# A change to a kernel

A Trainium2 kernel in Tile for eight cores. Each change is traced through the code before it is run; then its result is given, and at the end why.

## The inputs

From the reference program:

~~~python
D_MODEL = 1024
BATCH = 1
SEQ = 2048
DEPTH = 2
DEC_BATCH = 1
DEC_SEQ = 512
PAST_LEN = 128
GLA_HEADS = 4
GLA_DK = 128
GLA_DV = 128
GLA_KW = GLA_HEADS * GLA_DK
GLA_WIDTH = GLA_HEADS * GLA_DV
GLA_RANK = 16
GLA_TAU = 16.0
GLA_CHUNK = 64
SWA_HEADS = 8
SWA_KV_HEADS = 2
SWA_GROUP = SWA_HEADS // SWA_KV_HEADS
SWA_HD = 64
SWA_WIDTH = SWA_HEADS * SWA_HD
SWA_KVW = SWA_KV_HEADS * SWA_HD
WINDOW = 128
BLOCK = 128
REL_BUCKETS = 32
REL_MAX_DIST = 128
CONV_WIDTH = D_MODEL
CONV_K = 3
DN_ALPHA = (2 * DEPTH) ** 0.25
DN_BETA = (8 * DEPTH) ** -0.25
LN_EPS = 1e-5
NORM_EPS = 1e-6
N_EVEN = (DEPTH + 1) // 2
N_ODD = DEPTH // 2
EVEN_SPLITS = (GLA_KW, GLA_KW, GLA_WIDTH, GLA_WIDTH, 2 * GLA_RANK, SWA_WIDTH, SWA_KVW, SWA_KVW, SWA_WIDTH)
EVEN_IN = sum(EVEN_SPLITS)
EVEN_MIX = GLA_WIDTH + SWA_WIDTH
ODD_IN = 4 * CONV_WIDTH
kernel_name = "hybrid_gla_swa_shortconv_encoder"
_drawn_inputs = setup_float32
def setup_float32(seed: int = 0) -> dict:
    key = jax.random.key(0)
    ks = jax.random.split(key, 20)
    nrm = lambda k, shape, s: jax.random.normal(k, shape, jnp.float32) * s
    return {
        "x_prompt": nrm(ks[0], (BATCH, SEQ, D_MODEL), 1.0),
        "x_sample": nrm(ks[1], (DEC_BATCH, DEC_SEQ, D_MODEL), 1.0),
        "w_in_even": nrm(ks[2], (N_EVEN, D_MODEL, EVEN_IN), D_MODEL ** -0.5),
        "gla_w_up_fwd": nrm(ks[3], (N_EVEN, GLA_RANK, GLA_KW), GLA_RANK ** -0.5),
        "gla_b_fwd": nrm(ks[4], (N_EVEN, GLA_KW), 0.01),
        "gla_w_up_bwd": nrm(ks[5], (N_EVEN, GLA_RANK, GLA_KW), GLA_RANK ** -0.5),
        "gla_b_bwd": nrm(ks[6], (N_EVEN, GLA_KW), 0.01),
        "gla_norm_g": 1.0 + nrm(ks[7], (N_EVEN, GLA_DV), 0.01),
        "swa_sink": nrm(ks[8], (N_EVEN, SWA_HEADS), 0.5),
        "rel_bias": nrm(ks[9], (REL_BUCKETS, SWA_HEADS), 0.5),
        "w_out_even": nrm(ks[10], (N_EVEN, EVEN_MIX, D_MODEL), EVEN_MIX ** -0.5 * DN_BETA),
        "w_in_odd": nrm(ks[11], (N_ODD, D_MODEL, ODD_IN), D_MODEL ** -0.5),
        "conv_w": nrm(ks[12], (N_ODD, CONV_K, CONV_WIDTH), CONV_K ** -0.5),
        "w_out_odd": nrm(ks[13], (N_ODD, CONV_WIDTH, D_MODEL), CONV_WIDTH ** -0.5 * DN_BETA),
        "ln_g": 1.0 + nrm(ks[14], (DEPTH, D_MODEL), 0.01),
        "ln_b": nrm(ks[15], (DEPTH, D_MODEL), 0.01),
    }
def setup_float32(seed=0):
    import zlib
    import numpy as np
    out = dict(_drawn_inputs(seed))
    spreads = {}
    factors = {'gla_w_up_fwd': 4.976,
     'gla_b_fwd': 26.457,
     'gla_w_up_bwd': 4.897,
     'gla_b_bwd': 24.829,
     'gla_norm_g': 27.114,
     'swa_sink': 64.0,
     'rel_bias': 7.166,
     'ln_g': 3.842,
     'ln_b': 3.696}
    for name, (base, spread) in spreads.items():
        noise = np.random.default_rng([zlib.crc32(name.encode()), seed]).standard_normal(out[name].shape)
        drawn = base * np.exp(spread * noise) if base else spread * noise
        out[name] = jnp.asarray(drawn.astype(out[name].dtype))
    for name, factor in factors.items():
        out[name] = (out[name] * factor).astype(out[name].dtype)
    return out
def setup_inputs():
    return {k: jnp.asarray(v).astype(jnp.bfloat16) for k, v in setup_float32(0).items()}
~~~

## The kernel

This version passes the check below. Parts that the changes do not touch are left out, as marked.

~~~python
import math
import numpy as np
from concourse import bass, mybir
from concourse.libnrt import (
    PhysicalAddress,
    get_dma_mask_from_physical,
    logical_to_physical_core_id,
)
from concourse.kernels.custom_comms.operand import DstId, remote_transfer
BF = mybir.dt.bfloat16
F32 = mybir.dt.float32
AF = mybir.ActivationFunctionType
ALU = mybir.AluOpType
AX = mybir.AxisListType
POOL = mybir.EngineType.Pool
SP = mybir.EngineType.SP
NEG = -30000.0
SILU_SET = "silu_and_others"
RT2 = math.sqrt(2.0)
def input_shard_spec():
    return {"x_prompt": (None, "core_a", None), "x_sample": (None, "core_a", None)}
def _np_bf16():
    import ml_dtypes
    return ml_dtypes.bfloat16
def _bucket_onehot():
    m = np.arange(512)
# ... lines 27 to 35 left out
    for i in range(512):
        if n[i] <= 128:
            oh[bucket[i], i] = 1.0
        else:
            oh[32, i] = 1.0
    return oh
def _const_bf():
    p = np.arange(128)
    ident = np.eye(128)
    flip = np.eye(128)[::-1]
    t, i = p[:, None], p[None, :]
    mf = np.where((t > 63) & (t <= i), 1.0, 0.0) - np.where((t > i) & (t <= 63), 1.0, 0.0)
    mb = np.where((t >= i) & (t < 64), 1.0, 0.0) - np.where((t >= 64) & (t < i), 1.0, 0.0)
    hv = np.stack([p < 64, p >= 64], 1).astype(np.float64)
    ones = np.full((128, 128), 1.0 / 128)
    return np.concatenate(
        [ident, flip, -mf / 16, -mb / 16, -hv / 16, ones, _bucket_onehot()], 1
    ).astype(np.float32)
C_ID, C_FL, C_MF, C_MB, C_HV, C_ON, C_OH = 0, 128, 256, 384, 512, 514, 642
C_END = 642 + 512
def kernel(tc, ins, outs):
    nc = tc.nc
    bfnp = _np_bf16()
    cst_d = nc.inline_tensor(_const_bf().astype(bfnp), name="cst_tab")
    msk = np.where(np.arange(128)[:, None] > np.arange(128)[None, :], 1, 0)
    msk_d = nc.inline_tensor(np.tile(msk, (1, 4)).astype(np.uint8), name="mask_tab")
    pen = np.zeros((8, 2), np.float32)
# ... lines 63 to 65 left out
    tdram = nc.dram_tensor("tdram", [2, 512], BF)
    ph = {}
    def core_id(arm, r):
        key = (arm.node_id_4 & 1, arm.logical - arm.logical % 8 + r)
        if key not in ph:
            ph[key] = logical_to_physical_core_id(key[1], key[0], trn_type="TRN2")
        return ph[key]
    def sends(arm, cc, items):
        me = arm.pa.phys
        order = sorted(range(len(items)), key=lambda k: bin(get_dma_mask_from_physical(me, core_id(arm, items[k][0]))).count("1"))
        taken, out = 0, [None] * len(items)
        for k in order:
            r, src, dst, sem, n = items[k]
            pd = core_id(arm, r)
            free = get_dma_mask_from_physical(me, pd) & ~taken
# ... lines 81 to 85 left out
            out[k] = remote_transfer(
# ... lines 87 to 89 left out
                src=src,
                dst=dst,
            )
        cc.remote_dma_fused(out)
    from contextlib import ExitStack
    top = ExitStack()
    with top:
        cpool = top.enter_context(tc.sbuf_pool(name="consts", bufs=1))
        psA = top.enter_context(tc.psum_pool(name="psA", bufs=4))
        psT = top.enter_context(tc.psum_pool(name="psT", bufs=2))
        psS = top.enter_context(tc.psum_pool(name="psS", bufs=2))
        pid = nc.sync.partition_id()
        hh = pid % 4
        cst = cpool.tile([128, C_END], BF, name="cst")
        ident = cst[:, C_ID : C_ID + 128]
        mask = cpool.tile([128, 512], mybir.dt.uint8, name="mask")
        pent = cpool.tile([128, 2], F32, name="pent")
        wo = cpool.tile([128, 8, 1024], BF, name="wo")
        wi1 = cpool.tile([128, 4, 8, 512], BF, name="wi1")
        lnT = cpool.tile([128, 2, 8], BF, name="lnT")
        lnTf = cpool.tile([128, 2, 8], F32, name="lnTf")
        cw = cpool.tile([128, 3, 8], BF, name="cw")
        cwf = cpool.tile([128, 3, 8], F32, name="cwf")
        RY = cpool.tile([128, 8, 320], BF, name="RY")
        RF = cpool.tile([128, 2, 128], BF, name="RF")
        RG = cpool.tile([128, 2, 128], BF, name="RG")
        RH = cpool.tile([64, 2, 128], BF, name="RH")
        RV = cpool.tile([128, 2, 64], BF, name="RV")
        xo = cpool.tile([128, 3, 1024], BF, name="xo")
        xT1 = cpool.tile([128, 8, 324], BF, name="xT1")
        x1 = xo
        RE = cpool.tile([128, 2, 16], BF, name="RE")
        RJ = cpool.tile([128, 16], BF, name="RJ")
        epst = cpool.tile([128, 1], F32, name="epst")
        nc.gpsimd.memset(epst[:], 1e-6)
        lnsc = cpool.tile([128, 1], F32, name="lnsc")
        nc.gpsimd.memset(lnsc[:], math.log(128.0 ** -0.5))
        mhalf = cpool.tile([128, 1], F32, name="mhalf")
# ... lines 128 to 130 left out
        def after(inst, names):
            for nm in names:
                tc.add_manual_dep(
                    inst.ins, nm,
                    mybir.DependencyInfo(mybir.DependencyClass.NoSync, mybir.DependencyReason.DATA),
                    reason="activation table order",
                )
        def evac(out, in_, scale=None, eng=None):
            if eng is None:
                acts["n"] += 1
                eng = "a" if acts["n"] % 2 else "v"
            if eng == "a":
                if scale is None:
                    nc.scalar.activation(out, in_, AF.Copy)
                else:
                    nc.scalar.activation(out, in_, AF.Copy, scale=scale)
            else:
                if scale is None:
                    nc.vector.tensor_copy(out, in_)
                else:
                    nc.vector.tensor_scalar_mul(out, in_, scale)
        l0 = ExitStack()
        bpool = l0.enter_context(tc.sbuf_pool(name="attn", bufs=1))
        wk = l0.enter_context(tc.sbuf_pool(name="work", bufs=3))
        pa_ = ExitStack()
        apool = pa_.enter_context(tc.sbuf_pool(name="proj", bufs=1, side="right"))
        xp_ = ExitStack()
        xpool = xp_.enter_context(tc.sbuf_pool(name="xtok", bufs=8))
        wA = apool.tile([128, 8, 6, 128], BF, name="wA")
        wV = apool.tile([128, 8, 192], BF, name="wV")
        wup = bpool.tile([128, 256], BF, name="wup")
        rb = bpool.tile([128, 2], BF, name="rb")
        snk = bpool.tile([128, 2], BF, name="snk")
        snf = bpool.tile([128, 2], F32, name="snf")
        ng = bpool.tile([128, 1], BF, name="ng")
        ngf = bpool.tile([128, 1], F32, name="ngf")
        W = ins["w_in_even"][0]
        def wcols(off, n):
            return W[:, bass.ds(off, n)].rearrange("(k p) c -> p k c", p=128)
        XP, XS = ins["x_prompt"][0], ins["x_sample"][0]
        xg = [xpool.tile([128, 1024], BF, name="xg") for _ in range(10)]
        nc.gpsimd.memset(wA[:, :, 0, 96:128], 0.0)
        nc.gpsimd.memset(wup[:], 0.0)
        nc.gpsimd.memset(rb[:], 0.0)
        nc.gpsimd.memset(rb[32:64, :], NEG)
        def xload(t, e):
            src = XP[128 * t : 128 * t + 128, :] if t < 8 else XS[128 * (t - 8) : 128 * (t - 8) + 128, :]
            e.dma_start(out=xg[t][:], in_=src)
# ... lines 179 to 191 left out
        WI = ins["w_in_odd"][0].rearrange("(k p) (b f c) -> f b p k c", p=128, b=4, c=512)
        ldma.close()
        pid_g = nc.gpsimd.partition_id()
        hg = pid_g % 4
        q_ = nc.gpsimd
        q_.dma_start(out=rb[0:32, :], in_=ins["rel_bias"][:, bass.ds(hg * 2, 2)])
        q_.dma_start(out=wup[64:80, 0:128], in_=ins["gla_w_up_fwd"][0][:, bass.ds(hg * 128, 128)])
        q_.dma_start(out=wup[80:96, 128:256], in_=ins["gla_w_up_bwd"][0][:, bass.ds(hg * 128, 128)])
        q_.dma_start(out=wup[96:97, 0:128], in_=ins["gla_b_fwd"][:, bass.ds(hg * 128, 128)])
        q_.dma_start(out=wup[96:97, 128:256], in_=ins["gla_b_bwd"][:, bass.ds(hg * 128, 128)])
        q_.dma_start(out=snk[:], in_=ins["swa_sink"][0, bass.ds(hg * 2, 2)].partition_broadcast(128))
        q_.dma_start(out=pent[:], in_=pen_d[bass.ds(pid_g, 1), :].flatten().partition_broadcast(128))
        q_.dma_start(out=ng[:], in_=ins["gla_norm_g"][0].rearrange("(p o) -> p o", o=1))
        q_.dma_start(out=mask[:], in_=msk_d[:])
        nc.gpsimd.tensor_scalar(snf[:], snk[:], -1.0, None, ALU.mult)
        nc.gpsimd.tensor_scalar(ngf[:], ng[:], 0.5, None, ALU.mult)
        brev = bpool.tile([128, 2, 384], BF, name="brev")
        bias = bpool.tile([128, 2, 3, 384], BF, name="bias")
        def make_bias1():
            T2 = bpool.tile([2, 512], BF, name="T2")
            pt = psS.tile([128, 512], F32, name="sm", tag="sm")
            nc.tensor.matmul(pt[0:2, :], lhsT=rb[:, :], rhs=cst[:, C_OH : C_OH + 512], start=True, stop=True)
            nc.vector.tensor_scalar_mul(T2[:], pt[0:2, :], -1.0)
            nc.sync.dma_start(out=tdram[:], in_=T2[:])
            nc.sync.dma_start(out=wA[:, :, 5, :], in_=wcols(hh * 128 + 2848, 128))
            for a in range(2):
                nc.sync.dma_start(out=brev[:, a, :], in_=bass.AP(tdram, a * 512, [[1, 128], [1, 384]]))
            nc.sync.dma_start(out=wA[:, :, 2, :], in_=wcols(hh * 128, 128))
            nc.sync.dma_start(out=wA[:, :, 3, :], in_=wcols(hh * 128 + 512, 128))
            nc.sync.dma_start(out=wA[:, :, 4, :], in_=wcols(hh * 128 + 1536, 128))
        def make_bias2():
            for a in range(2):
                pb = psS.tile([128, 512], F32, name="sm", tag="sm")
                nc.tensor.matmul(pb[:, 0:384], lhsT=cst[:, C_FL : C_FL + 128], rhs=brev[:, a, :], start=True, stop=True)
                evac(bias[:, a, 0, :], pb[:, 0:384], eng="a" if a else "v")
                nc.gpsimd.tensor_scalar(bias[:, a, 1, 0:128], bias[:, a, 0, 0:128], pent[:, 0:1], None, ALU.add)
                nc.gpsimd.tensor_copy(bias[:, a, 1, 128:384], bias[:, a, 0, 128:384])
            for a in range(2):
                nc.gpsimd.tensor_copy(bias[:, a, 2, 0:256], bias[:, a, 0, 0:256])
                nc.gpsimd.tensor_scalar(bias[:, a, 2, 256:384], bias[:, a, 0, 256:384], pent[:, 1:2], None, ALU.add)
        xT = apool.tile([128, 8, 1280], BF, name="xT")
        kgd = bpool.tile([128, 14, 128], BF, name="kgd")
        sq = [bpool.tile([128, 1280], BF, name=f"sq{a}") for a in range(2)]
        sqf = bpool.tile([128, 1280], BF, name="sqf")
        vG = bpool.tile([128, 10, 128], BF, name="vG")
        vS = bpool.tile([128, 12, 192], BF, name="vS")
        zG = bpool.tile([128, 1280], BF, name="zG")
        zS = bpool.tile([128, 1280], BF, name="zS")
# ... lines 240 to 250 left out
        def proj(w, g, n):
            p = psA.tile([128, 512], F32, name="mm", tag="mm")
            for k in range(8):
                nc.tensor.matmul(
                    p[:, 0:n], lhsT=wA[:, k, w, :], rhs=xT[:, k, g * 512 : g * 512 + n],
                    start=(k == 0), stop=(k == 7),
                )
            return p
        spl = bpool.tile([128, 10, 256], BF, name="spl")
        chunk_k = [1, 2, 3, 4, 5, 6, 7, 8, 11, 12]
        lact = ExitStack()
        lact.enter_context(tc.manual_schedule(engines={mybir.EngineType.Activation, mybir.EngineType.PE, SP}))
        def xtr(t):
            if t % 2:
                tp = psS.tile([128, 1024], BF, name="tpx", tag="sm")
            else:
                tp = psT.tile([128, 1024], BF, name="tp", tag="tp")
            for k in range(8):
                nc.tensor.transpose(tp[:, k * 128 : k * 128 + 128], xg[t][:, k * 128 : k * 128 + 128], ident)
            tpv = tp[:].rearrange("p (k c) -> p k c", k=8)
            evac(xT[:, 0:4, t * 128 : t * 128 + 128], tpv[:, 0:4, :], eng="v")
            evac(xT[:, 4:8, t * 128 : t * 128 + 128], tpv[:, 4:8, :], eng="a")
        def kgd_proj(g):
            p = proj(0, g, 512 if g < 2 else 256)
            if g < 2:
                c0 = 1 + 4 * g
                evac(kgd[0:96, c0 : c0 + 4, :], p[0:96, :].rearrange("p (c t) -> p c t", t=128), eng="v")
            else:
                evac(kgd[0:96, 11:13, :], p[0:96, 0:256].rearrange("p (c t) -> p c t", t=128), eng="v")
        gn = (512, 512, 256)
        def z_proj(w, zt, g):
            n = gn[g]
            p = proj(w, g, n)
            ez = wk2.tile([128, 512], F32, name="ez", bufs=1)
            exps.append(nc.scalar.activation(ez[:, 0:n], p[:, 0:n], AF.Tanh, scale=0.5).ins.name)
            nc.vector.scalar_tensor_tensor(
                out=zt[:, g * 512 : g * 512 + n], in0=ez[:, 0:n], scalar=1.0, in1=p[:, 0:n],
                op0=ALU.add, op1=ALU.mult,
            )
        hs = bpool.tile([128, 10, 4], F32, name="hs")
        X = bpool.tile([128, 2, 12], F32, name="X")
        XD = bpool.tile([128, 2, 12], F32, name="XD")
        XW = bpool.tile([128, 2, 12], F32, name="XW")
        def chunk_decays():
            hs_p = psS.tile([128, 512], F32, name="sm", tag="sm")
            for c in range(10):
                for d in range(2):
                    o = c * 4 + d * 2
                    nc.tensor.matmul(
                        hs_p[:, o : o + 2], lhsT=spl[:, c, d * 128 : d * 128 + 128], rhs=cst[:, C_HV : C_HV + 2],
                        start=True, stop=True,
                    )
            nc.vector.tensor_copy(hs[:], hs_p[:, 0:40].rearrange("p (c x) -> p c x", x=4))
            for c0, n, e0 in ((0, 8, 0), (8, 2, 9)):
                for d in range(2):
                    lo, hi = 2 * d, 2 * d + 1
                    nc.gpsimd.tensor_copy(X[:, d, e0 : e0 + 1], hs[:, c0, lo : lo + 1])
                    nc.gpsimd.tensor_add(X[:, d, e0 + 1 : e0 + n], hs[:, c0 : c0 + n - 1, hi], hs[:, c0 + 1 : c0 + n, lo])
                    nc.gpsimd.tensor_copy(X[:, d, e0 + n : e0 + n + 1], hs[:, c0 + n - 1, hi : hi + 1])
            exps.append(nc.scalar.activation(XD[:], X[:], AF.Exp).ins.name)
        def prefix_decays():
            for c0, n, e0 in ((0, 8, 0), (8, 2, 9)):
                nc.gpsimd.tensor_copy(XW[:, 0, e0 : e0 + 1], XD[:, 0, e0 : e0 + 1])
                for e in range(e0 + 1, e0 + n):
                    nc.gpsimd.tensor_mul(XW[:, 0, e : e + 1], XW[:, 0, e - 1 : e], XD[:, 0, e : e + 1])
                nc.gpsimd.tensor_copy(XW[:, 1, e0 + n : e0 + n + 1], XD[:, 1, e0 + n : e0 + n + 1])
                for e in range(e0 + n - 1, e0, -1):
                    nc.gpsimd.tensor_mul(XW[:, 1, e : e + 1], XW[:, 1, e + 1 : e + 2], XD[:, 1, e : e + 1])
        wz = bpool.tile([128, 512], BF, name="wz")
        nc.vector.memset(wz[:], 0.0)
        pw = psA.tile([128, 512], F32, name="mm", tag="mm")
        for _ in range(6):
            nc.tensor.matmul(pw[:], lhsT=wz[:, 0:128], rhs=wz[:], start=True, stop=True)
        for t in range(4):
            xtr(t)
        kgd_proj(0)
        def gates(c2):
            p = psA.tile([128, 512], F32, name="mm", tag="mm")
            for j in range(2):
                nc.tensor.matmul(
                    p[:, j * 256 : j * 256 + 256], lhsT=kgd[:, chunk_k[2 * c2 + j], :], rhs=wup[:],
                    start=True, stop=True,
                )
            nc.scalar.activation(
                spl[:, 2 * c2 : 2 * c2 + 2, :], p[:].rearrange("p (c d) -> p c d", c=2), AF.Softplus, scale=-1.0
            )
        for t in range(4, 8):
            xtr(t)
# ... lines 339 to 347 left out
        for g in range(3):
            n = gn[g]
            o = g * 512
            p = proj(1, g, n)
            evac(sq[0][0:64, o : o + n], p[0:64, 0:n], scale=-0.125, eng="v")
            evac(sqf[64:128, o : o + n], p[64:128, 0:n], scale=-0.125, eng="a")
            nc.sync.dma_start(out=sq[1][0:64, o : o + n], in_=sqf[64:128, o : o + n])
            if g == 0:
# ... lines 356 to 373 left out
        def v_proj(ti):
            p = psA.tile([128, 512], F32, name="mm", tag="mm")
            for k in range(8):
                nc.tensor.matmul(
                    p[:, 0:192], lhsT=xT[:, k, ti * 128 : ti * 128 + 128], rhs=wV[:, k, :],
                    start=(k == 0), stop=(k == 7),
                )
            evac(vG[:, ti, :], p[:, 0:128], eng="a")
            evac(vS[:, ti, 64:128], p[:, 128:192], eng="v")
        xp_.close()
        lr = ExitStack()
        dpool = lr.enter_context(tc.sbuf_pool(name="late", bufs=1, reuse_waits="tile"))
        wk2 = lr.enter_context(tc.sbuf_pool(name="work2", bufs=2, reuse_waits="tile"))
        SF = dpool.tile([128, 2, 128], BF, name="SF")
        SG = dpool.tile([128, 2, 128], BF, name="SG")
        YG = bpool.tile([128, 4, 320], BF, name="YG")
        YS = bpool.tile([128, 4, 320], BF, name="YS")
        qd = [bpool.tile([128, 1280], BF, name=f"qd{d}") for d in range(2)]
        kd = [bpool.tile([128, 1280], BF, name=f"kd{d}") for d in range(2)]
        Sx = [bpool.tile([128, 385], F32, name=f"Sx{i}") for i in range(4)]
# ... lines 394 to 396 left out
        BO = (1, 2, 3, 4, 5, 6, 0, 7, 8, 9)
        def swa_a(u):
# ... lines 399 to 404 left out
            pS = psA.tile([128, 512], F32, name="mm", tag="mm")
            nc.tensor.matmul(
                pS[:, 0:384], lhsT=sq[a][:, b * 128 : b * 128 + 128],
                rhs=kgd[:, kc : kc + 3, :].rearrange("p c t -> p (c t)"), start=True, stop=True,
            )
            S = Sx[u % 4]
            mx = wk.tile([128, 1], F32, name="mx")
            nc.vector.tensor_tensor_reduce(
                out=S[:, 0:384], in0=pS[:, 0:384], in1=bias[:, a, var, :], scale=1.0,
                scalar=snf[:, a : a + 1], op0=ALU.add, op1=ALU.min, accum_out=mx[:],
            )
            swa_st[u] = [S, mx]
        def swa_b(u):
            S, mx = swa_st[u]
            P = wk.tile([128, 385], BF, name="P", bufs=4)
            den = wk.tile([128, 1], F32, name="den")
            exps.append(nc.scalar.activation(P[:], S[:], AF.Exp, bias=mx[:], scale=-1.0, accum_out=den[:]).ins.name)
            rd = wk.tile([128, 1], F32, name="rd")
            nc.vector.reciprocal(rd[:], den[:])
            dg = wk.tile([128, 128], BF, name="dg", bufs=4)
            nc.vector.tensor_scalar_mul(dg[:], ident, rd[:])
            swa_st[u] = [P, dg]
        def swa_c(u):
            P, dg = swa_st[u]
            tp = psT.tile([128, 512], F32, name="tpf", tag="tp")
            for j in range(3):
                nc.tensor.matmul(
                    tp[:, j * 128 : j * 128 + 128], lhsT=P[:, j * 128 : j * 128 + 128], rhs=dg[:],
                    start=True, stop=True,
                )
            PT = wk.tile([128, 384], BF, name="PT", bufs=6)
            evac(PT[:], tp[:, 0:384], eng="a")
            swa_st[u] = PT
        def swa_d(bi):
# ... lines 439 to 442 left out
            po = psS.tile([128, 512], F32, name="sm", tag="sm")
            m = 0
            for a in range(2):
                for j in range(3):
# ... lines 447 to 451 left out
                    lo = 64 if a == 0 else 0
                    nc.tensor.matmul(
                        po[:, 0:128], lhsT=vS[:, vt, lo : lo + 128], rhs=swa_st[2 * bi + a][:, j * 128 : j * 128 + 128],
                        start=(m == 0), stop=(m == 5),
                    )
                    m += 1
            if seq == 0:
                nc.vector.scalar_tensor_tensor(
                    out=YS[:, b // 2, (b % 2) * 128 : (b % 2) * 128 + 128], in0=po[:, 0:128], scalar=0.5,
                    in1=zS[:, b * 128 : b * 128 + 128], op0=ALU.mult, op1=ALU.mult,
                )
            else:
                nc.vector.scalar_tensor_tensor(
                    out=YS[:, 2 * bl : 2 * bl + 2, 256:320], in0=po[:, 0:128].rearrange("p (d t) -> p d t", d=2),
                    scalar=0.5, in1=zS[:, b * 128 : b * 128 + 128].rearrange("p (d t) -> p d t", d=2),
                    op0=ALU.mult, op1=ALU.mult,
                )
        def swa_step(i):
            if i < 20:
                swa_a(i)
            if 0 <= i - 1 < 20:
                swa_b(i - 1)
            if 0 <= i - 3 < 20:
                swa_c(i - 3)
            if i - 5 >= 0 and (i - 5) % 2 == 1 and i - 5 < 20:
                swa_d((i - 5) // 2)
# ... lines 478 to 482 left out
        def dexp(g):
            n = gn[g]
            o = g * 512
            for d in range(2):
                p = psA.tile([128, 512], F32, name="mm", tag="mm")
                for j in range(n // 128):
                    nc.tensor.matmul(
                        p[:, j * 128 : j * 128 + 128], lhsT=spl[:, g * 4 + j, d * 128 : d * 128 + 128],
                        rhs=cst[:, C_MF + 128 * d : C_MF + 128 * d + 128], start=True, stop=True,
                    )
                exps.append(nc.scalar.activation(kd[d][:, o : o + n], p[:, 0:n], AF.Exp, scale=-1.0).ins.name)
                exps.append(nc.scalar.activation(qd[d][:, o : o + n], p[:, 0:n], AF.Exp, bias=lnsc[:]).ins.name)
        def gproj(w, t_, g):
            n = gn[g]
            o = g * 512
            p = proj(w, g, n)
            for d in range(2):
                nc.vector.scalar_tensor_tensor(
                    out=t_[d][:, o : o + n], in0=t_[d][:, o : o + n], scalar=1e30, in1=p[:, 0:n],
                    op0=ALU.min, op1=ALU.mult,
                )
        kt_ = [dpool.tile([128, 10, 128], BF, name=f"kt{d}") for d in range(2)]
        def ktrans(g, d):
            tp = psT.tile([128, 1024], BF, name="tp", tag="tp")
            n = 4 if g < 2 else 2
            for j in range(n):
                c = g * 4 + j
                nc.tensor.transpose(tp[:, j * 128 : j * 128 + 128], kd[d][:, c * 128 : c * 128 + 128], ident)
            evac(kt_[d][:, g * 4 : g * 4 + n, :], tp[:, 0 : n * 128].rearrange("p (c t) -> p c t", t=128), eng="v" if d else "a")
        U = [dpool.tile([128, 10, 128], BF, name=f"U{d}") for d in range(2)]
        def chain(step):
            for d in range(2):
                for q_, (c0, n, e0) in enumerate(((0, 8, 0), (8, 2, 9))):
                    if step >= n:
                        continue
                    c = c0 + step if d == 0 else c0 + n - 1 - step
                    p = psS.tile([128, 512], F32, name="sm", tag="sm")
                    first = step == 0
                    if not first:
                        nc.tensor.matmul(p[:, 0:128], lhsT=ident, rhs=U[d][:, c, :], start=True, stop=False)
                    nc.tensor.matmul(p[:, 0:128], lhsT=kt_[d][:, c, :], rhs=vG[:, c, :], start=first, stop=True)
                    last = step == n - 1
                    e = e0 + (c - c0) + 1 if d == 0 else e0 + (c - c0)
                    if last:
                        dst = (SF if d == 0 else SG)[:, q_, :]
                    else:
                        dst = U[d][:, c + 1 if d == 0 else c - 1, :]
                    if d == 0:
                        nc.vector.tensor_scalar_mul(dst, p[:, 0:128], XD[:, d, e : e + 1])
                    else:
                        nc.scalar.activation(dst, p[:, 0:128], AF.Copy, scale=XD[:, d, e : e + 1])
        Pm = dpool.tile([128, 1280], BF, name="Pm")
        qw = [dpool.tile([128, 1280], BF, name=f"qw{d}") for d in range(2)]
        def qweight(c):
            for d in range(2):
                if c < 8:
                    e = c if d == 0 else c + 1
                else:
                    e = 9 + c - 8 if d == 0 else 9 + c - 8 + 1
                (nc.vector if d else nc.gpsimd).tensor_scalar(
                    qw[d][:, c * 128 : c * 128 + 128], qd[d][:, c * 128 : c * 128 + 128], XW[:, d, e : e + 1], None, ALU.mult
                )
        def score(g):
            nch = 4 if g < 2 else 2
            n = nch * 128
            o = g * 512
            pf = psA.tile([128, 512], F32, name="mm", tag="mm")
            pb = psA.tile([128, 512], F32, name="mm", tag="mm")
            for d, p in ((0, pf), (1, pb)):
                for j in range(nch):
                    c = (o // 128 + j) * 128
                    nc.tensor.matmul(
                        p[:, j * 128 : j * 128 + 128], lhsT=kd[d][:, c : c + 128], rhs=qd[d][:, c : c + 128],
                        start=True, stop=True,
                    )
            nc.scalar.activation(Pm[:, o : o + n], pf[:, 0:n], AF.Copy)
            nc.vector.copy_predicated(Pm[:, o : o + n], mask[:, 0:n], pb[:, 0:n])
        def qproj(g):
            gproj(2, qd, g)
            for c in range(4 * g, 4 * g + gn[g] // 128):
                qweight(c)
        def kproj(g):
            gproj(3, kd, g)
        def kt2(g):
            ktrans(g, 0)
            ktrans(g, 1)
        def send_states():
            for arm in tc.SwitchCoreId([POOL], n=256):
                r = arm.logical % 8
                if r < 4:
                    sends(arm, cc, [(r ^ 4, SF[:], RF[:], semS, 8)])
                else:
                    sends(arm, cc, [(r ^ 4, SG[:], RG[:], semS, 8)])
        def send_edges():
            for arm in tc.SwitchCoreId([POOL], n=256):
                r = arm.logical % 8
                ka, kb, va, vb = (8, 12, 7, 9) if r < 4 else (1, 11, 0, 8)
                sends(
                    arm, cc,
                    [(r ^ 4, kgd[0:64, c, :], RH[:, i, :], semH, 2) for i, c in enumerate((ka, kb))]
                    + [(r ^ 4, vS[:, c, 64:128], RV[:, i, :], semH, 2) for i, c in enumerate((va, vb))],
                )
            cc.wait_inc(semH, 8, acquire=[RH[:], RV[:]])
            for q_, cs in ((0, (0, 9)), (1, (10, 13))):
                for c in cs:
                    nc.gpsimd.tensor_copy(kgd[0:64, c, :], RH[:, q_, :])
            nc.gpsimd.tensor_copy(vS[:, 10:12, 64:128], RV[:])
        fill = [(0.8, v_proj, 0), (0.6, dexp, 0), (0.8, v_proj, 7), (0.8, v_proj, 8), (0.8, v_proj, 9), (0.0, send_edges)]
        fill += [(0.8, v_proj, 1), (0.8, v_proj, 2), (2.1, z_proj, 5, zS, 0), (0.6, dexp, 1)]
        fill += [(0.8, v_proj, t) for t in range(3, 7)]
        fill += [(2.1, kproj, 0), (0.6, kt2, 0), (0.4, dexp, 2), (2.1, kproj, 1), (2.1, z_proj, 5, zS, 1)]
        fill += [(0.6, kt2, 1), (1.0, kproj, 2), (0.4, kt2, 2)]
        fill += [(0.4, chain, 0), (2.1, qproj, 0), (0.4, chain, 1), (1.0, z_proj, 5, zS, 2), (0.4, chain, 2)]
        fill += [(0.6, score, 0), (0.4, chain, 3), (2.1, z_proj, 4, zG, 0), (0.4, chain, 4), (2.1, qproj, 1)]
        fill += [(0.4, chain, 5), (0.6, score, 1), (0.4, chain, 6), (2.1, z_proj, 4, zG, 1), (0.4, chain, 7), (0.0, send_states)]
        fill += [(1.0, z_proj, 4, zG, 2), (1.0, qproj, 2), (0.3, score, 2)]
        total = sum(f[0] for f in fill)
        st, acc = 0, 0.0
        for w_, fn, *args in fill:
            fn(*args)
            acc += w_
            while st < 26 * acc / (total - 2.0) - 0.5 and st < 26:
                swa_step(st)
                st += 1
        pa_.close()
        w2pool = top.enter_context(tc.sbuf_pool(name="w2", bufs=1, side="right", reuse_waits="tile"))
        wi2 = w2pool.tile([128, 4, 8, 512], BF, name="wi2")
        lnb = w2pool.tile([128, 4, 1024], BF, name="lnb")
        cc.wait_inc(semS, 8, acquire=[RF[:], RG[:]])
        while st < 26:
            swa_step(st)
            st += 1
        for arm in tc.SwitchCoreId([POOL], n=256):
            r = arm.logical % 8
# ... lines 617 to 620 left out
        for g in range(3):
# ... lines 622 to 624 left out
            p = psT.tile([128, 512], F32, name="go", tag="tp")
            for j in range(nch):
                c = g * 4 + j
                sl = slice(j * 128, j * 128 + 128)
                cs = slice(c * 128, c * 128 + 128)
                nc.tensor.matmul(p[:, sl], lhsT=vG[:, c, :], rhs=Pm[:, cs], start=(j == 0), stop=False)
                if c not in (0, 8):
                    nc.tensor.matmul(p[:, sl], lhsT=U[0][:, c, :], rhs=qd[0][:, cs], start=False, stop=False)
                if c not in (7, 9):
                    nc.tensor.matmul(p[:, sl], lhsT=U[1][:, c, :], rhs=qd[1][:, cs], start=False, stop=False)
            sq_ = 0 if g < 2 else 1
            nc.tensor.matmul(p[:, 0:n], lhsT=RF[:, sq_, :], rhs=qw[0][:, o : o + n], start=False, stop=False)
            nc.tensor.matmul(p[:, 0:n], lhsT=RG[:, sq_, :], rhs=qw[1][:, o : o + n], start=False, stop=True)
            ob = wk2.tile([128, 512], BF, name="ob", bufs=1)
            sqr = wk2.tile([128, 512], BF, name="sqr", bufs=1)
            nc.scalar.activation(sqr[:, 0:n], p[:, 0:n], AF.Square)
            nc.vector.scalar_tensor_tensor(
                out=ob[:, 0:n], in0=p[:, 0:n], scalar=ngf[:], in1=zG[:, o : o + n], op0=ALU.mult, op1=ALU.mult
            )
            pv = psS.tile([128, 512], F32, name="sm", tag="sm")
            nc.tensor.matmul(pv[:, 0:n], lhsT=cst[:, C_ON : C_ON + 128], rhs=sqr[:, 0:n], start=True, stop=True)
            rs = wk2.tile([128, 512], BF, name="rs", bufs=1)
            ls = wk2.tile([128, 512], F32, name="ls", bufs=1)
            after(nc.scalar.activation(ls[:, 0:n], pv[:, 0:n], AF.Ln, bias=epst[:]), [pre.ins.name])
            nc.scalar.activation(rs[:, 0:n], ls[:, 0:n], AF.Exp, scale=-0.5)
            if g < 2:
                nc.vector.tensor_mul(
# ... lines 652 to 667 left out
        def l0_mm(t, m, ro, ks):
            for i in range(2):
                if (t, i) not in l0sum:
                    if t < 2:
                        l0sum[t, i] = psA.tile([128, 512], F32, name="mm", tag="mm")
                    else:
                        l0sum[t, i] = psS.tile([128, 512], F32, name="sm", tag="sm")
                for k in ks:
                    nc.tensor.matmul(
                        l0sum[t, i][0:m, :], lhsT=RY[:, k, ro : ro + m], rhs=wo[:, k, i * 512 : i * 512 + 512],
                        start=(k == 4), stop=(k == 3),
                    )
# ... lines 680 to 693 left out
        wo1 = ep.tile([128, 8, 1024], BF, name="wo1")
        nc.gpsimd.tensor_copy(wo1[0:1, 0, 0:1], RY[0:1, 0, 0:1])
        nc.sync.dma_start(out=wo1[:], in_=ins["w_out_odd"][0].rearrange("(k p) c -> p k c", p=128))
        OB = [ep.tile([128, 8, 1024], BF, name="OB0"), wo, ep.tile([128, 4, 1024], BF, name="OB2")]
# ... lines 698 to 700 left out
        nrm0 = [ep.tile([128, 1024], BF, name=f"nrm{t}") for t in range(3)]
        def stats(t, m, psums, res, table):
            r = lw.tile([128, 1024], F32, name="r")
            sm = lw.tile([128, 2], F32, name="sm")
            ss2 = lw.tile([128, 2], F32, name="ss2")
            rsq = lw.tile([128, 512], BF, name="rsq", bufs=1)
            for i in range(2):
                h = slice(i * 512, i * 512 + 512)
                nc.vector.scalar_tensor_tensor(
                    out=r[0:m, h], in0=res[0:m, t, h], scalar=RT2,
                    in1=psums[i][0:m, :], op0=ALU.mult, op1=ALU.add, accum_out=sm[0:m, i : i + 1],
                )
                nc.scalar.activation(rsq[0:m, :], r[0:m, h], AF.Square, accum_out=ss2[0:m, i : i + 1])
            vb = lw.tile([128, 1], F32, name="vb")
            nc.vector.tensor_scalar(vb[0:m, :], ss2[0:m, 0:1], 1.0 / 1024, 1e-5, ALU.mult, ALU.add)
            mv = lw.tile([128, 1], F32, name="mv")
            nc.vector.tensor_scalar(mv[0:m, :], sm[0:m, 0:1], sm[0:m, 1:2], 1.0 / 1024, ALU.add, ALU.mult)
            ve = lw.tile([128, 1], F32, name="ve")
            nc.vector.scalar_tensor_tensor(
                out=ve[0:m, :], in0=mv[0:m, :], scalar=mv[0:m, :], in1=vb[0:m, :], op0=ALU.mult, op1=ALU.subtract,
                reverse1=True,
            )
            rstd = lw.tile([128, 1], F32, name="rstd")
            if table:
                lv = lw.tile([128, 1], F32, name="lv")
                i0 = nc.scalar.activation(lv[0:m, :], ss2[0:m, 1:2], AF.Ln, scale=1.0 / 1024, bias=ve[0:m, :])
                after(i0, table)
                i1 = nc.scalar.activation(rstd[0:m, :], lv[0:m, :], AF.Exp, scale=-0.5)
                lnexp.append(i1.ins.name)
            else:
                v2 = lw.tile([128, 1], F32, name="v2")
                nc.vector.scalar_tensor_tensor(
                    out=v2[0:m, :], in0=ss2[0:m, 1:2], scalar=1.0 / 1024, in1=ve[0:m, :], op0=ALU.mult, op1=ALU.add,
                )
                nc.gpsimd.tensor_tensor(rstd[0:m, :], v2[0:m, :], mhalf[0:m, :], ALU.pow)
            return r, mv, rstd
        lnexp = []
        for t, m, ro, xc in tiles:
# ... lines 739 to 741 left out
            r, mv, rstd = stats(t, m, ps, xo, [pre.ins.name])
            nc.vector.tensor_scalar(n[0:m, :], r[0:m, :], mv[0:m, 0:1], rstd[0:m, :], ALU.subtract, ALU.mult)
            tp = psT.tile([128, 1024], BF, name="tp", tag="tp")
            for k in range(8):
                nc.tensor.transpose(tp[:, k * 128 : k * 128 + m], n[0:m, k * 128 : k * 128 + 128], cst[0:m, C_ID : C_ID + m])
            for k in range(8):
                if t == 1 and k % 2:
                    nc.scalar.activation(
                        xT1[:, k, xc : xc + m], tp[:, k * 128 : k * 128 + m], AF.Identity,
                        scale=lnTf[:, 0, k : k + 1], bias=lnTf[:, 1, k : k + 1],
                    )
                else:
# ... lines 754 to 763 left out
        def proj1(f, b_, c0, c1, pool=psA, tag="mm"):
            w = wi1 if f < 4 else wi2
            p = pool.tile([128, 512], F32, name=tag, tag=tag)
            for k in range(8):
                nc.tensor.matmul(
                    p[:, 0 : c1 - c0], lhsT=w[:, b_, k, (f % 4) * 128 : (f % 4) * 128 + 128], rhs=xT1[:, k, c0:c1], start=(k == 0), stop=(k == 7)
                )
            return p
# ... lines 772 to 776 left out
        tb = ep.tile([128, 8, 324], BF, name="tb")
        te = ep.tile([128, 2, 2, 8], BF, name="te")
        gg = ep.tile([128, 8, 324], BF, name="gg")
        cv = ep.tile([128, 8, 324], BF, name="cv")
        for c0, c1 in ((0, 129), (129, 324)):
          n = c1 - c0
          for f in range(8):
            pc = proj1(f, 1, c0, c1)
            cg = lw.tile([128, 324], BF, name="cg")
# ... lines 786 to 790 left out
            a = lw.tile([128, 322], BF, name="ca")
            nc.scalar.activation(a[:], tb[:, f, 0:322], AF.Copy, scale=cwf[:, 0, f : f + 1])
            b2 = lw.tile([128, 322], BF, name="cb")
# ... lines 794 to 800 left out
        for e, (c0, c1) in enumerate(((1, 259), (256, 322))):
# ... lines 802 to 814 left out
        def out_tile(t, m, xc):
            ps = []
            for i in range(2):
                p = psT.tile([128, 512], F32, name="ot", tag="tp")
                for k in range(8):
                    nc.tensor.matmul(
                        p[0:m, :], lhsT=gg[:, k, xc : xc + m], rhs=wo1[:, k, i * 512 : i * 512 + 512],
                        start=(k == 0), stop=(k == 7),
                    )
                ps.append(p)
            return stats(t, m, ps, x1, [pre3.ins.name] if t == 2 else None)
        def out_apply(t, m, r, mv, rstd):
            last = t == 2
            nb = lw.tile([128, 1], F32, name="nb")
            nc.vector.tensor_scalar(nb[0:m, :], mv[0:m, :], rstd[0:m, :], -1.0, ALU.mult, ALU.mult)
            y = lw.tile([128, 1024], BF, name="y")
            yo = ep.tile([128, 1024], BF, name=f"yo{t}")
# ... lines 832 to 877 left out
        ew = ep.tile([128, 2, 2, 8], F32, name="ew")
        for e, (w_, c0, c1) in enumerate(((0, 1, 259), (2, 256, 322))):
# ... lines 880 to 882 left out
        for blk, (c0, c1) in enumerate(((1, 129), (129, 257), (259, 323))):
            n = c1 - c0
            per = 512 // n
            def bank_proj(f, b_, banks):
                if f % per == 0:
                    banks.append(psA.tile([128, 512], F32, name="mm", tag="mm"))
                w = wi1 if f < 4 else wi2
                o = (f % per) * n
                for k in range(8):
                    nc.tensor.matmul(
                        banks[-1][:, o : o + n], lhsT=w[:, b_, k, (f % 4) * 128 : (f % 4) * 128 + 128],
                        rhs=xT1[:, k, c0:c1], start=(k == 0), stop=(k == 7),
                    )
            zz = lw.tile([128, 1024], BF, name="zz")
# ... lines 897 to 927 left out
~~~

## The check

Each version is built for the chip and then run in the instruction-level simulator with its race detector on. The run must end, and the outputs must be finite and agree with the reference within bounds. A version can fail by a data race, a semaphore race, a deadlock, NaN or inf, wrong values, a read of memory that it has not written, or a refusal by the build. The simulator fills memory that was never written with NaN and refuses most reads of bytes that still belong to an earlier tile. Tile gives a tile its slot at its first write; tiles of one tag take their slots in the order in which the code first writes them, while other ready work may be reordered; a deadlock over slots is found when the kernel is built. The race detector takes semaphore waits and drains, with what follows from them, as order. Queue order serves between TensorE's matmuls and transposes, except in the row-tile case below; on another engine it does not order a compute instruction's write after an earlier compute instruction's read, whatever the distance. It also counts as data races, when nothing orders them, two engines on one PSUM bank and 32-partition quadrant, reads included; two matmuls from different row tiles of one tiling mode into one bank and quadrant; and two Pool instructions in which different Q7 cores both read or both write the same 16 partitions, the cores being counted from each operand's start partition. A wait on an engine's compute instruction covers its earlier compute instructions. Most reads of SBUF or PSUM bytes last written under another tensor's name are refused, padding included.

## Change 1, to the kernel above

~~~diff
--- before.py
+++ after.py
@@ -156,6 +156,8 @@
         apool = pa_.enter_context(tc.sbuf_pool(name="proj", bufs=1, side="right"))
         xp_ = ExitStack()
         xpool = xp_.enter_context(tc.sbuf_pool(name="xtok", bufs=8))
+        wz = bpool.tile([128, 512], BF, name="wz")
+        nc.vector.memset(wz[:], 0.0)
         wA = apool.tile([128, 8, 6, 128], BF, name="wA")
         wV = apool.tile([128, 8, 192], BF, name="wV")
         wup = bpool.tile([128, 256], BF, name="wup")
@@ -316,8 +318,6 @@
                 nc.gpsimd.tensor_copy(XW[:, 1, e0 + n : e0 + n + 1], XD[:, 1, e0 + n : e0 + n + 1])
                 for e in range(e0 + n - 1, e0, -1):
                     nc.gpsimd.tensor_mul(XW[:, 1, e : e + 1], XW[:, 1, e + 1 : e + 2], XD[:, 1, e : e + 1])
-        wz = bpool.tile([128, 512], BF, name="wz")
-        nc.vector.memset(wz[:], 0.0)
         pw = psA.tile([128, 512], F32, name="mm", tag="mm")
         for _ in range(6):
             nc.tensor.matmul(pw[:], lhsT=wz[:, 0:128], rhs=wz[:], start=True, stop=True)
@@ -510,27 +510,42 @@
                 nc.tensor.transpose(tp[:, j * 128 : j * 128 + 128], kd[d][:, c * 128 : c * 128 + 128], ident)
             evac(kt_[d][:, g * 4 : g * 4 + n, :], tp[:, 0 : n * 128].rearrange("p (c t) -> p c t", t=128), eng="v" if d else "a")
         U = [dpool.tile([128, 10, 128], BF, name=f"U{d}") for d in range(2)]
-        def chain(step):
-            for d in range(2):
-                for q_, (c0, n, e0) in enumerate(((0, 8, 0), (8, 2, 9))):
-                    if step >= n:
-                        continue
-                    c = c0 + step if d == 0 else c0 + n - 1 - step
-                    p = psS.tile([128, 512], F32, name="sm", tag="sm")
-                    first = step == 0
-                    if not first:
-                        nc.tensor.matmul(p[:, 0:128], lhsT=ident, rhs=U[d][:, c, :], start=True, stop=False)
-                    nc.tensor.matmul(p[:, 0:128], lhsT=kt_[d][:, c, :], rhs=vG[:, c, :], start=first, stop=True)
-                    last = step == n - 1
-                    e = e0 + (c - c0) + 1 if d == 0 else e0 + (c - c0)
-                    if last:
-                        dst = (SF if d == 0 else SG)[:, q_, :]
-                    else:
-                        dst = U[d][:, c + 1 if d == 0 else c - 1, :]
-                    if d == 0:
-                        nc.vector.tensor_scalar_mul(dst, p[:, 0:128], XD[:, d, e : e + 1])
-                    else:
-                        nc.scalar.activation(dst, p[:, 0:128], AF.Copy, scale=XD[:, d, e : e + 1])
+        W = [dpool.tile([128, 10, 128], BF, name=f"W{d}") for d in range(2)]
+        kv = {}
+        def kv_mm(items):
+            p = psA.tile([128, 512], F32, name="mm", tag="mm")
+            for j, (d, c) in enumerate(items):
+                nc.tensor.matmul(
+                    p[:, j * 128 : j * 128 + 128], lhsT=kt_[d][:, c, :], rhs=vG[:, c, :], start=True, stop=True
+                )
+                kv[d, c] = p[:, j * 128 : j * 128 + 128]
+        def link(d, c):
+            c0, n, e0 = (0, 8, 0) if c < 8 else (8, 2, 9)
+            prev = c - 1 if d == 0 else c + 1
+            if not c0 <= prev < c0 + n:
+                nc.vector.tensor_copy(W[d][:, c, :], kv[d, c])
+            else:
+                e = e0 + (prev - c0) + 1 if d == 0 else e0 + (prev - c0)
+                nc.vector.scalar_tensor_tensor(
+                    out=W[d][:, c, :], in0=W[d][:, prev, :], scalar=XD[:, d, e : e + 1], in1=kv[d, c],
+                    op0=ALU.mult, op1=ALU.add,
+                )
+                nc.gpsimd.tensor_scalar(U[d][:, c, :], W[d][:, prev, :], XD[:, d, e : e + 1], None, ALU.mult)
+            if c == (c0 + n - 1 if d == 0 else c0):
+                e = e0 + (c - c0) + 1 if d == 0 else e0 + (c - c0)
+                nc.vector.tensor_scalar_mul((SG if d else SF)[:, c0 // 8, :], W[d][:, c, :], XD[:, d, e : e + 1])
+        def chain(part):
+            if part == 2:
+                kv_mm([(0, 8), (1, 9), (0, 9), (1, 8)])
+                for i in range(2):
+                    link(0, 8 + i)
+                    link(1, 9 - i)
+                return
+            kv_mm([(0, 4 * part + i) for i in range(4)])
+            kv_mm([(1, 7 - 4 * part - i) for i in range(4)])
+            for i in range(4):
+                link(0, 4 * part + i)
+                link(1, 7 - 4 * part - i)
         Pm = dpool.tile([128, 1280], BF, name="Pm")
         qw = [dpool.tile([128, 1280], BF, name=f"qw{d}") for d in range(2)]
         def qweight(c):
@@ -591,11 +606,10 @@
         fill += [(0.8, v_proj, 1), (0.8, v_proj, 2), (2.1, z_proj, 5, zS, 0), (0.6, dexp, 1)]
         fill += [(0.8, v_proj, t) for t in range(3, 7)]
         fill += [(2.1, kproj, 0), (0.6, kt2, 0), (0.4, dexp, 2), (2.1, kproj, 1), (2.1, z_proj, 5, zS, 1)]
-        fill += [(0.6, kt2, 1), (1.0, kproj, 2), (0.4, kt2, 2)]
-        fill += [(0.4, chain, 0), (2.1, qproj, 0), (0.4, chain, 1), (1.0, z_proj, 5, zS, 2), (0.4, chain, 2)]
-        fill += [(0.6, score, 0), (0.4, chain, 3), (2.1, z_proj, 4, zG, 0), (0.4, chain, 4), (2.1, qproj, 1)]
-        fill += [(0.4, chain, 5), (0.6, score, 1), (0.4, chain, 6), (2.1, z_proj, 4, zG, 1), (0.4, chain, 7), (0.0, send_states)]
-        fill += [(1.0, z_proj, 4, zG, 2), (1.0, qproj, 2), (0.3, score, 2)]
+        fill += [(0.6, kt2, 1), (0.6, chain, 0), (1.0, kproj, 2), (0.4, kt2, 2), (0.6, chain, 1), (0.3, chain, 2), (0.0, send_states)]
+        fill += [(2.1, qproj, 0), (0.6, score, 0), (1.0, z_proj, 5, zS, 2), (2.1, z_proj, 4, zG, 0)]
+        fill += [(2.1, qproj, 1), (0.6, score, 1), (2.1, z_proj, 4, zG, 1)]
+        fill += [(1.0, qproj, 2), (0.3, score, 2), (1.0, z_proj, 4, zG, 2)]
         total = sum(f[0] for f in fill)
         st, acc = 0, 0.0
         for w_, fn, *args in fill:
~~~

### Trace

1. The hunks in order.
 - `wz` and its `nc.vector.memset` move up to just after `xpool`: same pool `bpool`, same 1024 B per partition.
 - `chain(step)` is replaced. New are `W[d]` (two `dpool` tiles, [128,10,128] BF), dict `kv`, `kv_mm` (tag "mm" in psA), `link` on DVE and Pool, and `chain(part)`. The old psS "sm" tiles and ACT Copy calls go.
 - `fill` is reordered: three `chain` items of weights 0.6, 0.6, 0.3 replace eight of 0.4, `send_states` comes earlier, and `z_proj` items 5/g2 and 4/g2 move. `total` changes, so the pacing of `swa_step` changes.

2. `wz`. Its readers are the warm-up matmuls `lhsT=wz[:, 0:128], rhs=wz[:]`, traced long after the memset. This closes: one writer, under the same name, before the first read.

3. Is the new recurrence equal to the old? Old: U[next] = XD[e]·(U[c] + kv[c]). New: W[c] = W[prev]·XD[e(prev)] + kv[c], and U[c] = W[prev]·XD[e(prev)].
 - Forward, c=0: prev=-1, so a copy. c=1: prev=0, e=1. c=4: prev=3, e=4. c=7: prev=6, e=7, then SF[:,0] with e=8.
 - Backward, c=7: prev=8 is outside 0..7, so a copy. c=6: e=7. c=0: prev=1, e=1, then SG[:,0] with e=0.
 - Second sequence: c=8 forward is a copy, then c=9 has e=10 and SF[:,1] has e=11. Backward c=9 is a copy, then c=8 has e=10 and SG[:,1] has e=9.
 These are the old indices, and 11 is inside the 12 columns. `U[0]` at 0 and 8 and `U[1]` at 7 and 9 stay unwritten, and `if c not in (0, 8)` and `(7, 9)` skip them. The extra bf16 rounding of W is small.

4. Operands. `scalar_tensor_tensor` takes W from SBUF, an fp32 [128,1] scalar, and one PSUM input, `kv[d, c]`. The Trainium skill's page on PSUM allows one PSUM tensor input on VectorE. The Pool `tensor_scalar` reads only SBUF. All operands start at partition 0, so neither Q7 ownership nor quadrants differ.

5. PSUM. Do four `start=True` matmuls in one bank spoil each other? Each is a complete group on its own 128 columns. The Trainium skill's PSUM page says that `first_mm` clears bits and not data, so earlier results stay. DVE reads of slice 0 follow all four writes of that bank, since `kv_mm` is traced before `link` and same-bank pairs of two engines are serialized. Two "mm" slots of four are held until the links end. The links depend only on PE results and XD, not on a later PE item, so no slot cycle is seen.

6. Inputs of `chain`. Part 0 needs kt0 chunks 0-3 and kt1 chunks 4-7: `kt2` 0 and 1 are before it. Part 1 needs the same groups. Part 2 needs chunks 8 and 9: `kt2` 2 is before it. All ten `v_proj` calls come earlier. The call to `chunk_decays`, which writes XD, is in left-out lines, and it is not a fill item. `send_states` reads SF and SG after part 2; DVE writes both, and DVE waits for no Pool result to do so.

7. Space. W adds 5120 B. The printed tiles, rounded to 32 B, with `w2` open beside `late`: consts 70720, attn 59616, work 9120, late 24064, work2 7168, w2 40960. The sum is 211648 against about 208 KiB, leaving about 1,200 B. Any tiles in left-out lines are not counted, so this is a narrow fit rather than a proven one.

8. Pacing. `swa_step` consumes zS, vS and others by tracing order. Does each `swa_d` still come after the `z_proj` that writes its columns? The weights accumulate as follows:
 - through `send_edges` 3.8; v1 and v2 5.4; z(zS,0) 7.5; dexp 1 8.1; v3..v6 11.3;
 - kproj 0 13.4; kt2 0 14.0; dexp 2 14.4; kproj 1 16.5; z(zS,1) 18.6;
 - kt2 1 19.2; chain 0 19.8; kproj 2 20.8; kt2 2 21.2; chain 1 21.8; chain 2 22.1;
 - qproj 0 24.2; score 0 24.8; z(zS,2) 25.8; z(zG,0) 27.9; qproj 1 30.0; score 1 30.6; z(zG,1) 32.7; qproj 2 33.7; score 2 34.0; z(zG,2) 35.0.
 So `total` is 35.0 and the divisor is 33.0. The old list sums to 18.6 + 2.0 + 3.2 + 4.2 + 1.0 + 1.2 + 4.2 + 2.3 = 36.7, divisor 34.7.

9. First trips. `swa_d` runs when i-5 is odd: i=6 gives bi=0, i=8 gives bi=1. Step 6 needs 26·acc/33 - 0.5 > 6, that is acc > 8.25, met at 8.9. `z_proj` 5/g0 (7.5) and v0..v2 are done. Step 8 (block 2, needs v3) needs acc > 10.8, met at 11.3 after v6. Both close.

10. Middle trip, after `kproj, 1`, acc = 16.5. New bound: 26·16.5/33 - 0.5 = 12.5, so the `while` runs st=12. There `i - 5` = 7 is odd, giving `swa_d(3)`, and `BO[3]` is 4. The line turning bi into b is left out, but `BO` is the printed order of ten blocks, and the branch writing `YS[:, b // 2, ...]` reads `in1=zS[:, b * 128 : b * 128 + 128]`, which is zS[:, 512:640].
 The writer is `z_proj(5, zS, 1)`, writing `zt[:, g * 512 : g * 512 + n]`, columns 512..1023. It is the next fill item (18.6), traced after this read.
 The old bound was 26·16.5/34.7 - 0.5 = 11.86, so st stopped at 11 and step 12 came after z(zS,1). The smaller `total` moved it.

11. Does anything repair that order? Dependencies follow tracing order, so the later write of zS becomes a write-after-read and waits for the read. Printed writers of zS are only the three `z_proj` items, and only g=0 (columns 0..511) has run. A memset of zS in left-out lines would give finite wrong values instead, but none is printed.

12. Last trips. Step 22 (block 8, zS group 2) needs acc > 28.6, met at 30.0 after z(zS,2) at 25.8. Step 24 (block 9) needs acc > 31.1, met at 32.7. Step 14 needs acc > 18.4, met at 18.6, after z(zS,1). Only block 4 is early.

13. Weighing. The recurrence, banks and operands hold, and space is narrow but fits on the printed tiles. The pacing fault is certain on every schedule: DVE's `swa_d(3)` multiplies by zS[:, 512:640] before any printed instruction has written it. The forecast is a read of never-written memory. If the simulator lets the read go on, its NaN fill would enter YS and the output.

Verdict before the run: it reads memory that it has not written, or goes out of bounds (chance of passing: 5 in 100).

### Result

The version read memory that it had not written, or went out of bounds.

~~~text
concourse.bass_interp.WorkerFailure: Worker process crashed during simulation: 1 (exit code 1), 2 (exit code 1), 6 (exit code 1)
Worker 1 raised RuntimeError: Attempt to read data for sbuf tensor zS_211 (id: 56) accessed memory that's uninitialized
(The other workers' errors are in this exception's `raised`, and on stderr.)
~~~

## Trying a fix

Step 10 found it: the message's `zS_211` is `zS`, whose columns 512 to 639 `swa_d(3)` reads at st=12, bound 12.5, before `z_proj(5, zS, 1)`. The repair traces that writer before acc reaches 16.5's steps; swapping it with `kproj, 1` keeps the weights and pacing.

~~~diff
--- before.py
+++ after.py
@@ -606,5 +606,5 @@
         fill += [(0.8, v_proj, 1), (0.8, v_proj, 2), (2.1, z_proj, 5, zS, 0), (0.6, dexp, 1)]
         fill += [(0.8, v_proj, t) for t in range(3, 7)]
-        fill += [(2.1, kproj, 0), (0.6, kt2, 0), (0.4, dexp, 2), (2.1, kproj, 1), (2.1, z_proj, 5, zS, 1)]
+        fill += [(2.1, kproj, 0), (0.6, kt2, 0), (0.4, dexp, 2), (2.1, z_proj, 5, zS, 1), (2.1, kproj, 1)]
         fill += [(0.6, kt2, 1), (0.6, chain, 0), (1.0, kproj, 2), (0.4, kt2, 2), (0.6, chain, 1), (0.3, chain, 2), (0.0, send_states)]
         fill += [(2.1, qproj, 0), (0.6, score, 0), (1.0, z_proj, 5, zS, 2), (2.1, z_proj, 4, zG, 0)]
~~~

At acc 14.4 the bound is 10.85, so step 10 is the last before the moved projection; step 12 follows it at 16.5. `kproj, 1` still precedes `kt2, 1`, and group 2 of zS is written at 25.8, before step 22. No tile is added, and the failing version had already been built. The remaining risk is a race or a value error in the new chain that the first fault hid, or a changed slot order. Chance of passing: 85 in 100.

The patched version passed the check.

The run confirms that tracing `z_proj, 5, zS, 1` before step 12 removes the fault in the simulator, and that no race, slot or value fault lay behind it; the patched version was not run on a chip. The swap cures the order and keeps every part of the change; `kproj, 1` merely comes one item later. The divisor `(total - 2.0)` is another place, since a larger one delays step 12.

## Why change 1 failed

A read takes what writers traced earlier have left; a write traced later can only wait for it. Before the change the larger sum of weights, 36.7, kept the bound at 11.86, and only that held step 12 back. Nothing in the code asserts the order, in the patched version either. A chip would be harmed: by the code, the multiply takes whatever bytes are in that SBUF region, giving wrong `YS` (not run).

The trace in hindsight. The forecast was right. Step 10 decided it, with the weights recounted in step 8.

Step 7 holds as a count of the printed tiles. It rightly left the left-out tiles open; the failing version was built and reached the simulator, and the patched version has the same tiles, so the space sufficed. Step 11 left open a memset of zS in left-out lines; the message closes that. Step 10 rested on the left-out line that turns bi into b; the run of the patched version, which changes only this order, bears its reading out. The patched version keeps `chain`, `link` and `W`, so the doubts of steps 3 to 6 are closed for the simulator. One clause of step 6 says too much, that DVE waits for no Pool result: the links read `XD`, which ScalarE computes from `X`, and Pool writes `X` in `chunk_decays`. That wait is on earlier Pool work and not on the later `send_states`, so it closes no cycle.

To carry over. When a list of weighted work items is reordered or reweighted and a loop paces other work by the running sum over the total, recompute the total and check for each paced step that its producer item is traced before it.
